# A change to a kernel

A Trainium2 kernel in Tile. Each change is traced through the code before it is run; then its result is given, and at the end why.

## The inputs

From the reference program:

~~~python
D_MODEL = 1024
BATCH = 1
SEQ = 256
DEPTH = 2
GRID_W = 64
CTX_LEN = 256
N_HEADS = 8
N_KV_HEADS = 2
HEAD_DIM = 128
Q_PER_KV = N_HEADS // N_KV_HEADS
ROPE_THETA = 10000.0
Q_BLOCK = 128
GLA_HEADS = 4
GLA_DK = D_MODEL // 2 // GLA_HEADS
GLA_DV = D_MODEL // GLA_HEADS
GLA_RANK = 16
GLA_TAU = 16.0
GLA_CHUNK = 64
CONV_CH = D_MODEL
CONV_WIDTH = 31
D_FF = -(-8 * D_MODEL // (3 * 256)) * 256
ALPHA = (2.0 * DEPTH) ** 0.25
BETA = (8.0 * DEPTH) ** -0.25
NORM_EPS = 1e-6
ATT_Q = N_HEADS * HEAD_DIM
ATT_KV = N_KV_HEADS * HEAD_DIM
GLA_K = GLA_HEADS * GLA_DK
GLA_V = GLA_HEADS * GLA_DV
N_BRANCH = 3
MEM_SPLITS = (ATT_KV, ATT_KV, GLA_K, GLA_V, 2 * GLA_RANK)
REST_SPLITS = (ATT_Q, GLA_K, GLA_V, 2 * CONV_CH, N_BRANCH * D_MODEL)
MEM_COLS = sum(MEM_SPLITS)
IN_COLS = MEM_COLS + sum(REST_SPLITS)
kernel_name = 'hybrid_gla_conformer_gqa_diffusion_trunk'
_drawn_inputs = setup_inputs
def setup_inputs(seed: int = 0) -> dict:
    key = jax.random.key(seed)
    ks = jax.random.split(key, 27)
    def nrm(i, shape, scale):
        return jax.random.normal(ks[i], shape, jnp.float32) * scale
    D = D_MODEL
    L = DEPTH
    return {
        'x': nrm(0, (BATCH, SEQ, D), 1.0),
        'c': nrm(1, (BATCH, D), 1.0),
        'ctx': nrm(2, (BATCH, CTX_LEN, D), 1.0),
        'c_ctx': nrm(3, (D,), 1.0),
        'w_ada': nrm(4, (L, D, 6 * D), 0.3 * D ** -0.5),
        'b_ada': nrm(5, (L, 6 * D), 0.02),
        'w_in': nrm(6, (L, D, IN_COLS), D ** -0.5),
        'q_norm': 1.0 + nrm(7, (L, HEAD_DIM), 0.02),
        'k_norm': 1.0 + nrm(8, (L, HEAD_DIM), 0.02),
        'w_att_o': nrm(9, (L, ATT_Q, D), ATT_Q ** -0.5),
        'gla_w_a2': nrm(10, (L, 2, GLA_RANK, GLA_K), GLA_RANK ** -0.5),
        'gla_b_a': nrm(11, (L, 2, GLA_K), 0.5),
        'gla_norm': 1.0 + nrm(12, (L, GLA_DV), 0.02),
        'w_gla_o': nrm(13, (L, GLA_V, D), GLA_V ** -0.5),
        'conv_w_dw': nrm(14, (L, CONV_WIDTH, 1, CONV_CH), CONV_WIDTH ** -0.5),
        'conv_b_dw': nrm(15, (L, CONV_CH), 0.02),
        'conv_ln_g': 1.0 + nrm(16, (L, CONV_CH), 0.02),
        'conv_ln_b': nrm(17, (L, CONV_CH), 0.02),
        'w_conv_o': nrm(18, (L, CONV_CH, D), CONV_CH ** -0.5),
        'w_out': nrm(19, (L, D, D), BETA * D ** -0.5),
        'ln1_g': 1.0 + nrm(20, (L, D), 0.02),
        'ln1_b': nrm(21, (L, D), 0.02),
        'w_ff_gate': nrm(22, (L, D, D_FF), D ** -0.5),
        'w_ff_up': nrm(23, (L, D, D_FF), D ** -0.5),
        'w_ff_down': nrm(24, (L, D_FF, D), BETA * D_FF ** -0.5),
        'ln2_g': 1.0 + nrm(25, (L, D), 0.02),
        'ln2_b': nrm(26, (L, D), 0.02),
    }
def setup_inputs(seed=0):
    import zlib
    import numpy as np
    out = dict(_drawn_inputs(seed))
    spreads = {}
    factors = {'ctx': 8.0,
     'c_ctx': 8.0,
     'b_ada': 6.691,
     'q_norm': 8.0,
     'k_norm': 8.0,
     'w_att_o': 7.242,
     'gla_w_a2': 8.0,
     'gla_b_a': 8.0,
     'gla_norm': 28.108,
     'conv_b_dw': 8.0,
     'conv_ln_g': 29.324,
     'conv_ln_b': 28.357}
    for name, (base, spread) in spreads.items():
        noise = np.random.default_rng([zlib.crc32(name.encode()), seed]).standard_normal(out[name].shape)
        drawn = base * np.exp(spread * noise) if base else spread * noise
        out[name] = jnp.asarray(drawn.astype(out[name].dtype))
    for name, factor in factors.items():
        out[name] = (out[name] * factor).astype(out[name].dtype)
    return out
~~~

## The kernel

This version passes the check below. Parts that the changes do not touch are left out, as marked.

~~~python
import math
import numpy as np
import concourse.bacc as bacc
import concourse.bass as bass
import concourse.tile as tile
from concourse import mybir
from concourse.bass_utils import run_bass_kernel_spmd
from concourse.masks import make_identity
F32 = mybir.dt.float32
F32R = mybir.dt.float32r
U8 = mybir.dt.uint8
BF16 = mybir.dt.bfloat16
AF = mybir.ActivationFunctionType
ALU = mybir.AluOpType
AX = mybir.AxisListType
DEPTH = 2
D = 1024
KC = 8
NH = 8
HD = 128
GH = 4
CW = 31
DFF = 2816
FC = DFF // 128
ALPHA = (2.0 * DEPTH) ** 0.25
EPS = 1e-6
QSCALE = 128 ** -0.5
CONV_LAG = (2500, 2500)
NX_GLU, NX_FF = 2, 3
LEVELS = (1, 2, 4, 8, 16, 32, 64)
OFF = {1: 0, 2: 256, 4: 384, 8: 448, 16: 480, 32: 496, 64: 504, 128: 508}
NSUM = 510
FM_KG, FM_QG, FM_R, FM_GA, FM_GG, FM_GATE = 0, 4, 8, 16, 24, 32
C_TAP, C_CB, C_CG, C_CBETA, C_BA, C_GN, C_QN, C_KN, NCOL = 0, 248, 256, 264, 272, 280, 282, 283, 284
def cap(t, off, dims):
    a = t[:]
    return bass.AP(tensor=a.tensor, offset=a.offset + off, ap=[list(a.ap[0])] + [list(d) for d in dims])
def win(y, sel, off):
    return cap(y, sel.start * 271 + off, [[271, sel.stop - sel.start], [1, 256]])
class Trunk:
    BUFS = dict(hl=32, y=8, qt=8, kv=2, g=6, raw=3, whi=3, wlo=2, t4=4, tA=3, tB=5, pt=2, S=4, h1=4, sm=32, st=6,
                mc=3, half=1, cacc=1, jk=1)
    def __init__(self, nc, tc, I, O, pool, psum, cpool):
        self.nc, self.tc, self.I, self.O = nc, tc, I, O
        self.pool, self.psum, self.cpool = pool, psum, cpool
        self.n = 0
        self.fenced = self.lastmm = None
        self.bg = []
    def nm(self, s):
        self.n += 1
        return f"{s}_{self.n}"
    def T(self, tag, shape, dt=F32, name=None):
        return self.pool.tile(shape, dt, tag=tag, bufs=self.BUFS[tag], name=self.nm(name or tag))
    def PS(self, tag, shape=(128, 512)):
        return self.psum.tile(list(shape), F32, tag=tag, bufs=dict(mm=4, tr=2, sd=2)[tag], name=self.nm(tag))
    def step(self, n=1):
        for _ in range(n):
            for g in self.bg[:2]:
                try:
                    next(g)
                except StopIteration:
                    self.bg.remove(g)
    def rstd(self, out, in_, mul, add, n):
        nc = self.nc
        t = self.T("sm", [128, 4])
        if mul is None:
            nc.gpsimd.tensor_scalar(out=t[:, :n], in0=in_, scalar1=add, scalar2=None, op0=ALU.add)
        else:
            nc.gpsimd.tensor_scalar(out=t[:, :n], in0=in_, scalar1=mul, scalar2=add, op0=ALU.mult, op1=ALU.add)
        nc.gpsimd.tensor_tensor(out=out, in0=t[:, :n], in1=self.mhalf.to_broadcast([128, n]), op=ALU.pow)
    def split(self, hi, lo, src, eng=None):
        nc = self.nc
        nc.scalar.activation(out=hi, in_=src, func=AF.Copy)
        (eng or nc.vector).tensor_tensor(out=lo, in0=src, in1=hi.bitcast(F32), op=ALU.subtract)
    def wload(self, src, n=1024):
        nc, tc = self.nc, self.tc
        with tc.high_priority(offset=3000):
            raw = self.T("raw", [128, 1024])
            nc.sync.dma_start(out=raw[:, :n], in_=src)
            hi = self.T("whi", [128, 1024], F32R)
            lo = self.T("wlo", [128, 1024], F32R)
            self.split(hi[:, :n], lo[:, :n], raw[:, :n])
        return hi, lo
    def mm(self, *a, **k):
        i = self.nc.tensor.matmul(*a, **k)
        if self.fenced is not None:
            self.tc.add_manual_dep(i.ins, self.fenced, mybir.DependencyInfo(
                mybir.DependencyClass.NoSync, mybir.DependencyReason.DATA), reason="order")
            self.fenced = None
        self.lastmm = i.ins.name
    def fence(self):
        self.fenced = self.lastmm
    def mm3(self, ps, w, xs, first, last):
        (wh, wl), (xh, xl) = w, xs
        mm = self.mm
        mm(ps, wh, xh, start=first, stop=False)
        mm(ps, wh, xl, start=False, stop=False)
        mm(ps, wl, xh, start=False, stop=last)
    def fm(self, src, ps, mov, m=128):
        hi, lo = self.wload(src, KC * m)
        for k in range(KC):
            s = slice(k * m, (k + 1) * m)
            self.mm3(ps, (hi[:, s], lo[:, s]), mov[k], k == 0, k == KC - 1)
    def tm(self, srcs, stat, tiles, ncol=512, pss=None):
        pss = [self.PS("mm") for _ in tiles]
        nk = 2 * len(srcs)
        for j, src in enumerate(srcs):
            hi, lo = self.wload(src, 2 * ncol)
            for i, t in enumerate(tiles):
                for kk in range(2):
                    k = 2 * j + kk
                    s = slice(kk * ncol, (kk + 1) * ncol)
                    xh, xl = stat(t, k)
                    mm = self.mm
                    o = pss[i][:, :ncol]
                    mm(o, xh, hi[:, s], start=(k == 0), stop=False)
                    mm(o, xh, lo[:, s], start=False, stop=False)
                    mm(o, xl, hi[:, s], start=False, stop=(k == nk - 1))
            self.step()
        return pss
    def consts(self):
        nc, I, cp = self.nc, self.I, self.cpool
        def C(name, shape, dt=F32):
            return cp.tile(shape, dt, name=name)
# ... lines 125 to 137 left out
    def load_consts(self):
        nc, I = self.nc, self.I
        mf = self.T("t4", [128, len(LEVELS), 128], name="mf")
        nc.sync.dma_start(out=mf, in_=I["masks"])
        nc.vector.tensor_copy(self.masks, mf)
    def layer_consts(self, l):
        nc, I = self.nc, self.I
        cols = self.cpool.tile([128, NCOL], F32, tag="cols", bufs=1, name=self.nm("cols"))
# ... lines 146 to 150 left out
        nc.sync.dma_start(out=qk, in_=I["qknorm"][l].unsqueeze(0).to_broadcast([128, 2, 128]))
        cs = self.T("tB", [128, 2, 2, 128], name="cs")
        nc.sync.dma_start(out=cs, in_=I["cossin"])
        self.rope = [self.T("tA", [128, 2, 2, 128], name="rope") for _ in range(2)]
# ... lines 155 to 158 left out
    def silu_c(self):
        nc = self.nc
        c = self.T("tB", [128, KC, 32])
        nc.sync.dma_start(out=c, in_=self.I["cc"])
        t = self.T("tB", [128, KC, 32])
        nc.scalar.activation(out=t, in_=c, func=AF.Tanh, scale=0.5)
        nc.vector.tensor_scalar(out=t, in0=t, scalar1=0.5, scalar2=0.5, op0=ALU.mult, op1=ALU.add)
        nc.vector.tensor_tensor(out=self.sc, in0=t, in1=c, op=ALU.mult)
    def ada_gen(self, l, r, res):
        nc, I = self.nc, self.I
        ps = self.PS("mm")
        for k in range(KC):
            for hf in range(2):
# ... lines 172 to 174 left out
                for g in range(2):
                    gg = 2 * hf + g
                    nc.tensor.matmul(ps[32 * gg:32 * gg + 32, :], self.sc[:, k, :], raw[:, g * 512:(g + 1) * 512],
                                     start=(k == 0), stop=(k == KC - 1))
            yield
        b = self.T("tB", [128, 512])
        nc.sync.dma_start(out=b, in_=I["b_ada"][l, r])
        m = self.T("tB", [128, 512])
        nc.vector.tensor_tensor(out=m, in0=ps, in1=b, op=ALU.add)
        tr = self.PS("tr", (128, 4, 128))
# ... lines 185 to 205 left out
        yield
    def stats(self, st):
        nc = self.nc
        mv = self.T("sm", [128, 2])
        nc.vector.bn_aggr(out=mv, in_=st)
        rs = self.T("sm", [128, 1])
        self.rstd(rs, mv[:, 1:2], None, EPS, 1)
        return mv, rs
    def modulate(self, xn, s, shc, scc, h, col):
        nc = self.nc
        for k2 in range(0, KC, 2):
# ... lines 217 to 221 left out
            for kk in range(2):
# ... lines 223 to 225 left out
                nc.scalar.activation(out=hi[:, a], in_=tr[:, kk, :], func=AF.Identity,
                                     scale=scc[:, k:k + 1], bias=shc[:, k:k + 1])
                t = self.T("h1", [128, 256], name="mt")
                nc.vector.tensor_scalar(out=t, in0=tr[:, kk, :], scalar1=scc[:, k:k + 1], scalar2=shc[:, k:k + 1],
                                        op0=ALU.mult, op1=ALU.add)
                nc.vector.tensor_tensor(out=lo[:, a], in0=t, in1=hi[:, a].bitcast(F32), op=ALU.subtract)
    def k_proc(self, t, ps, rope):
        nc = self.nc
        ss = self.T("sm", [128, 2])
        for v in range(2):
            jk = self.T("jk", [128, 128], BF16)
            nc.scalar.activation(out=jk, in_=ps[:, v * 128:(v + 1) * 128], func=AF.Square,
                                 accum_out=ss[:, v:v + 1])
        rk = self.T("sm", [128, 2])
        self.rstd(rk, ss, 1.0 / HD, EPS, 2)
        nc.scalar.activation(out=self.v[:, t, :], in_=ps[:, 256:512], func=AF.Copy)
        kn = self.T("h1", [128, 2, 128], name="kn")
        nc.vector.tensor_tensor(out=kn, in0=ps[:, :256].rearrange("p (v d) -> p v d", v=2),
                                in1=rk.unsqueeze(2).to_broadcast([128, 2, 128]), op=ALU.mult)
        if rope:
            kr = self.T("h1", [128, 2, 128], name="kr")
            self.roped(kn, kr, self.rope[1][:, t], 2, nc.gpsimd)
            kn = kr
        tr = self.PS("tr", (128, 2, 128))
        for v in range(2):
            nc.tensor.transpose(tr[:, v, :], kn[:, v, :], self.ident)
        nc.scalar.activation(out=self.kT[:, :, t * 128:(t + 1) * 128], in_=tr, func=AF.Copy,
                             scale=1.0 if rope else self.col[:, C_KN:C_KN + 1])
    def roped(self, x, c, tab, n, eng):
        eng.tensor_tensor(out=c, in0=x, in1=tab[:, 0:1, :].to_broadcast([128, n, 128]), op=ALU.mult)
        eng.tensor_tensor(out=x, in0=x, in1=tab[:, 1:2, :].to_broadcast([128, n, 128]), op=ALU.mult)
        sw = x.rearrange("p n (i two) -> p n i two", two=2)
        cw = c.rearrange("p n (i two) -> p n i two", two=2)
        eng.tensor_tensor(out=cw, in0=cw, in1=sw[:, :, :, ::-1], op=ALU.add)
    def q_proc(self, t, n, ps, rope):
        nc = self.nc
        ss = self.T("sm", [128, 4])
        for h in range(4):
            jk = self.T("jk", [128, 128], BF16)
            nc.scalar.activation(out=jk, in_=ps[:, h * 128:(h + 1) * 128], func=AF.Square,
                                 accum_out=ss[:, h:h + 1])
        sc = self.cpool.tile([128, 4], F32, tag="qsc", bufs=16, name=self.nm("qsc"))
        self.rstd(sc, ss, None, HD * EPS, 4)
        pv = ps.rearrange("p (h d) -> p h d", h=4)
        qr = self.T("tB", [128, 4, 128], name="qr")
        if rope:
            self.roped(pv, qr, self.rope[0][:, t], 4, nc.vector)
        else:
            nc.scalar.activation(out=qr, in_=pv, func=AF.Copy)
        tr = self.PS("tr", (128, 4, 128))
        for h in range(4):
            nc.tensor.transpose(tr[:, h, :], qr[:, h, :], self.ident)
        qT = self.T("qt", [128, 4, 128], name="qT")
        nc.scalar.activation(out=qT, in_=tr, func=AF.Copy, scale=1.0 if rope else self.col[:, C_QN:C_QN + 1])
        self.qT[(t, n)] = (qT, sc)
    def attend(self, st, n, oa, ntok):
        nc = self.nc
        ko = 0 if st == 0 else 256
        nk = 512 - ko
        nkc = nk // 128
        for hh in range(4):
            h = 4 * n + hh
            for tt in range(2):
                t = 2 * st + tt
                qT, sc = self.qT[(t, n)]
                ps = self.PS("sd")
                nc.tensor.matmul(ps[:, :nk], qT[:, hh, :], self.kT[:, n, ko:512], start=True, stop=True)
                mx = self.T("sm", [128, 1])
                nc.vector.tensor_reduce(out=mx, in_=ps[:, :nk], op=ALU.max, axis=AX.X)
                nb = self.T("sm", [128, 1])
                nc.vector.scalar_tensor_tensor(out=nb, in0=mx, scalar=-1.0, in1=sc[:, hh:hh + 1],
                                               op0=ALU.mult, op1=ALU.mult)
                P = self.T("tA", [128, 512], name="P")
                sm = self.T("sm", [128, 1])
                nc.scalar.activation(out=P[:, :nk], in_=ps[:, :nk], func=AF.Exp, scale=sc[:, hh:hh + 1], bias=nb,
                                     accum_out=sm)
                ri = self.T("sm", [128, 1])
                nc.vector.reciprocal(out=ri, in_=sm)
                nc.vector.tensor_scalar(out=P[:, :nk], in0=P[:, :nk], scalar1=ri, scalar2=None, op0=ALU.mult)
                tr = self.PS("tr", (128, 4, 128))
                for c in range(nkc):
                    nc.tensor.transpose(tr[:, c, :], P[:, c * 128:(c + 1) * 128], self.ident)
                pt = self.T("pt", [128, 4, 128], name="pt")
                nc.scalar.activation(out=pt[:, :nkc], in_=tr[:, :nkc, :], func=AF.Copy)
                po = self.PS("sd", (128, 128))
                for c in range(nkc):
                    nc.tensor.matmul(po, self.v[:, ko // 128 + c, n * 128:(n + 1) * 128],
                                     pt[:, c, :], start=(c == 0), stop=(c == nkc - 1))
                cpg = 512 // ntok
                hi, lo = oa[h // cpg]
                a = (h % cpg) * 256 + t * 128
                self.split(hi[:, a:a + 128], lo[:, a:a + 128], po)
            yield
    def gla_prep(self, h):
        nc = self.nc
        ea = self.T("t4", [128, 2, 512], name="ea")
        sums = [self.T("t4", [128, 2, NSUM], name="sums") for _ in range(2)]
        w2 = self.T("h1", [128, 2, 128], name="w2")
        nc.sync.dma_start(out=w2[:32], in_=self.I["w2"][self.l, h])
        for d in range(2):
            ps = self.PS("sd")
            nc.tensor.matmul(ps, w2[:32, d, :], self.glrT, start=True, stop=True)
            b = self.col[:, C_BA + d * 4 + h:C_BA + d * 4 + h + 1]
            nc.scalar.activation(out=ea[:, d, :], in_=ps, func=AF.Abs, bias=b)
            for s in range(2):
                nc.vector.tensor_scalar(out=sums[s][:, d, 0:256], in0=ps[:, s * 256:(s + 1) * 256], scalar1=b,
                                        scalar2=0.0, op0=ALU.add, op1=ALU.min)
        nc.scalar.activation(out=ea, in_=ea, func=AF.Exp, scale=-1.0)
        nc.scalar.activation(out=ea, in_=ea, func=AF.Ln, bias=1.0)
        for s in (1, 0):
            g = sums[s][:, :, 0:256]
            nc.vector.tensor_tensor(out=g, in0=g, in1=ea[:, :, s * 256:(s + 1) * 256], op=ALU.subtract)
            for lev in LEVELS:
                a, n = OFF[lev], 256 // lev
                nc.vector.tensor_tensor(out=sums[s][:, :, a + n:a + n + n // 2], in0=sums[s][:, :, a:a + n:2],
                                        in1=sums[s][:, :, a + 1:a + n:2], op=ALU.add)
            nc.scalar.activation(out=sums[s], in_=sums[s], func=AF.Exp, scale=1.0 / 16)
        return sums
    def gla_head(self, h, kq, vg, og, last):
        nc = self.nc
        W = 256
        E = self.gla_prep(h)
        yield
        X, at = {}, {}
        order = (1, 0)
        for s in order:
            X[s] = self.T("t4", [128, 4, W], name="X")
            nc.scalar.activation(out=cap(X[s], W, [[2 * W, 2], [1, W]]),
                                 in_=kq[s][:, 0:1, :].to_broadcast([128, 2, W]), func=AF.Copy)
            if last and s == 1:
                continue
            nc.vector.tensor_tensor(out=cap(X[s], 2 * W, [[-2 * W, 2], [1, W]]), in0=E[s][:, :, 0:W],
                                    in1=kq[s][:, 1:2, :].to_broadcast([128, 2, W]), op=ALU.mult)
            at[s] = self.T("h1", [128, 2, 128], name="at")
            ps = self.PS("sd", (128, 2, 128))
            for c in range(2):
                a = slice(c * 128, (c + 1) * 128)
                nc.tensor.matmul(ps[:, c, :], kq[s][:, 0, a], kq[s][:, 1, a], start=True, stop=True)
            nc.vector.tensor_tensor(out=at[s], in0=ps, in1=self.diag2.unsqueeze(1).to_broadcast([128, 2, 128]),
                                    op=ALU.mult)
        yield
        for i, lev in enumerate(LEVELS):
            nb = W // (2 * lev)
            for s in order:
                full = not (last and s == 1)
                if full:
                    ps = self.PS("sd", (128, 2, 128))
                    dims = [[2 * W + lev, 2], [1, lev]]
                    if 64 // lev > 1:
                        dims = [[2 * lev, 64 // lev]] + dims
                    if lev == 1:
                        kk = kq[s][:, 0, :]
                    else:
                        kk = self.T("h1", [128, W], name="kk")
# ... lines 380 to 401 left out
            if i % 2:
                yield
        S = {}
        for s in order:
            need = [(0, 0), (1, 1)] if s == 0 else [(0, 0), (0, 1), (1, 1), (1, 0)]
            tr = self.PS("tr", (128, 4, 128))
            for i, (d, c) in enumerate(need):
                nc.tensor.transpose(tr[:, i, :], X[s][:, 1 + 2 * d, c * 128:(c + 1) * 128], self.ident)
            kt = self.T("tB", [128, 4, 128], name="kt")
            nc.scalar.activation(out=kt[:, :len(need)], in_=tr[:, :len(need)], func=AF.Copy)
            before = {}
            if s == 0:
                before[(0, 0)], before[(1, 1)] = S[0], S[1]
            for r in range(len(need) // 2):
                up = self.PS("sd", (128, 2, 256))
                for d in range(2):
                    i = r if d == 0 else len(need) // 2 + r
                    c = need[i][1]
                    nc.tensor.matmul(up[:, d, :], kt[:, i, :], vg[s][:, c, :], start=True, stop=True)
                    new = self.T("S", [128, 256], name="S")
                    old = before.get((d, c))
                    if old is None:
                        nc.scalar.activation(out=new, in_=up[:, d, :], func=AF.Copy)
                    else:
# ... lines 426 to 431 left out
                    else:
                        S[d] = new
            yield
            if last and s == 1:
                continue
            tr = self.PS("tr", (128, 2, 2, 128))
            for c in range(2):
                a = slice(c * 128, (c + 1) * 128)
                ps = self.PS("sd")
                ops = [(at[s][:, c, :], vg[s][:, c, :])]
                for d in range(2):
                    if before.get((d, c)) is not None:
                        ops.append((X[s][:, 2 - 2 * d, a], before[(d, c)]))
                for i, (l, r) in enumerate(ops):
                    nc.tensor.matmul(ps[:, :256], l, r, start=(i == 0), stop=(i == len(ops) - 1))
                on = self.T("h1", [128, 256], name="on")
# ... lines 448 to 450 left out
                self.rstd(rs, ss, 1.0 / 256, EPS, 1)
                nc.scalar.activation(out=on, in_=ps[:, :256], func=AF.Copy, scale=rs)
                for e in range(2):
                    nc.tensor.transpose(tr[:, e, c, :], on[:, e * 128:(e + 1) * 128], self.ident)
            for e in range(2):
                o = og[2 * h + e] if not last else og[h]
                a = slice(s * W, (s + 1) * W) if not last else slice(e * W, (e + 1) * W)
                nc.scalar.activation(out=o[:, a], in_=tr[:, e].rearrange("p c t -> p (c t)"), func=AF.Copy,
                                     scale=self.hcol[:, C_GN + e:C_GN + e + 1])
            yield
    def conv_gen(self, ys, grp, ntok, hl):
        nc = self.nc
        cpg = 512 // ntok
        y = ys[grp]
        for ci in range(cpg):
            k = grp * cpg + ci
            tap = lambda t: self.hcol[:, C_TAP + k * CW + t:C_TAP + k * CW + t + 1]
            cb = self.col[:, C_CB + k:C_CB + k + 1]
            sel = slice(0, 2) if cpg == 1 else slice(ci, ci + 1)
            n = 2 if cpg == 1 else 1
            acc = self.T("cacc", [128, n, 256], name="acc")
            nc.vector.tensor_scalar(out=acc, in0=win(y, sel, 0), scalar1=tap(0), scalar2=cb,
                                    op0=ALU.mult, op1=ALU.add)
            order = [t for t in range(1, CW) if t != 15] + [15]
            for i, t in enumerate(order):
                out = win(y, sel, 15) if t == 15 else acc
                nc.vector.scalar_tensor_tensor(out=out, in0=win(y, sel, t), scalar=tap(t), in1=acc,
                                               op0=ALU.mult, op1=ALU.add)
                if i % 8 == 7:
                    yield
            yv = win(y, sel, 15)
            if k == 0:
                nc.gpsimd.tensor_copy(self.csum_v(ntok), yv)
            else:
                nc.gpsimd.tensor_tensor(out=self.csum_v(ntok), in0=self.csum_v(ntok), in1=yv, op=ALU.add)
            yield
    def csum_v(self, ntok):
        return self.csum.rearrange("p (s t) -> p s t", t=256)[:, :ntok // 256, :]
    def conv_fin(self, ys, ntok, hl):
        nc = self.nc
        cpg = 512 // ntok
        ng = KC // cpg
# ... lines 493 to 545 left out
    def post_load(self, t, xsrc):
        u = [self.T("hl", [128, 512], name="u") for _ in range(2)]
        for n in range(2):
            self.nc.sync.dma_start(out=u[n], in_=xsrc[t][:, n * 512:(n + 1) * 512])
        return u, self.T("st", [128, 2, 6])
    def post_a(self, us, n, ps, fs, gate):
        nc = self.nc
        u, st = us
        t1 = self.T("tB", [128, 512], name="pt1")
        nc.vector.scalar_tensor_tensor(out=t1, in0=ps, scalar=fs, in1=gate[:, n * 512:(n + 1) * 512], op0=ALU.mult, op1=ALU.mult)
        nc.vector.scalar_tensor_tensor(out=u[n], in0=u[n], scalar=ALPHA, in1=t1, op0=ALU.mult, op1=ALU.add)
        nc.vector.bn_stats(out=st[:, n, :], in_=u[n])
    def post_b(self, t, us, ln, xdst, nxt):
        nc = self.nc
        u, st = us
        mv, rs = self.stats(st)
        st = self.T("st", [128, 2, 6])
        for n in range(2):
            a = slice(n * 512, (n + 1) * 512)
            nc.vector.tensor_scalar(out=u[n], in0=u[n], scalar1=mv[:, 0:1], scalar2=rs,
                                    op0=ALU.subtract, op1=ALU.mult)
            nc.vector.tensor_tensor(out=u[n], in0=u[n], in1=ln[0][:, a], op=ALU.mult)
            nc.vector.tensor_tensor(out=u[n], in0=u[n], in1=ln[1][:, a], op=ALU.add)
            nc.sync.dma_start(out=xdst[t][:, a], in_=u[n])
            if nxt is not None:
                nc.vector.bn_stats(out=st[:, n, :], in_=u[n])
        if nxt is None:
            return
        mv, rs = self.stats(st)
        xn = [self.T("tB", [128, 512], name="xn") for _ in range(2)]
        for n in range(2):
            nc.vector.tensor_scalar(out=xn[n], in0=u[n], scalar1=mv[:, 0:1], scalar2=rs,
                                    op0=ALU.subtract, op1=ALU.mult)
        nxt[t] = xn
    def out_phase(self, srcs, stat, tiles, fs, l, lni, xsrc, xdst, nxt):
        nc, I = self.nc, self.I
        ln = []
        for i in range(2):
            b = self.T("t4", [128, 1024], name="lnb")
            nc.sync.dma_start(out=b, in_=I["lnrows"][l, 2 * lni + i].unsqueeze(0).to_broadcast([128, 1024]))
            ln.append(b)
        for st in range(len(tiles) // 2):
            ts = tiles[2 * st:2 * st + 2]
            gate = self.T("t4", [128, 1024], name="gate")
            nc.sync.dma_start(out=gate, in_=self.grow[2 * l + lni][st:st + 1, :].to_broadcast([128, 1024]))
            us = {t: self.post_load(t, xsrc) for t in ts}
            for n in range(2):
                pss = self.tm(srcs[n], stat, ts)
                for i, t in enumerate(ts):
                    self.post_a(us[t], n, pss[i], fs, gate)
                    if n == 1:
                        self.post_b(t, us[t], ln, xdst, nxt)
    def run(self):
        nc, tc, I, O = self.nc, self.tc, self.I, self.O
        self.consts()
        xn = {}
        for t in range(4):
            x = [self.T("hl", [128, 512], name="x0") for _ in range(2)]
            st = self.T("st", [128, 2, 6])
            for n in range(2):
                nc.sync.dma_start(out=x[n], in_=I["x"][t][:, n * 512:(n + 1) * 512])
                nc.vector.bn_stats(out=st[:, n, :], in_=x[n])
            mv, rs = self.stats(st)
            for n in range(2):
                nc.vector.tensor_scalar(out=x[n], in0=x[n], scalar1=mv[:, 0:1], scalar2=rs, op0=ALU.subtract,
                                        op1=ALU.mult)
            xn[t] = x
# ... lines 613 to 617 left out
        for _ in self.ada_gen(0, 0, mod):
# ... lines 619 to 625 left out
    def layer(self, l, xn, mod, x0, x1, x2, mgd):
        nc, tc, I = self.nc, self.tc, self.I
        last = l == DEPTH - 1
        tiles = [0, 1] if last else [0, 1, 2, 3]
        ntok = 128 * len(tiles)
        cpg = 512 // ntok
        ng = KC // cpg
        self.l = l
        self.layer_consts(l)
        ada = []
        def step(n=1):
            if ada:
                try:
                    next(ada[0])
                except StopIteration:
                    ada.pop(0)
            self.step(n)
        def movs(units):
            return [(units[k // cpg][0][:, (k % cpg) * ntok:(k % cpg + 1) * ntok],
                     units[k // cpg][1][:, (k % cpg) * ntok:(k % cpg + 1) * ntok])
                    for k in range(len(units) * cpg)]
        def group(src, g, mov, sl=None):
            ps = self.PS("mm")
            for ci in range(cpg):
                if sl is None:
                    self.fm(src(g * cpg + ci), ps[:, ci * ntok:(ci + 1) * ntok], mov)
                else:
                    self.fm(src(g * cpg + ci), ps[:, sl], [(a[:, sl], b[:, sl]) for a, b in mov])
                step()
            return ps
        def staged(first, total, prep, body):
            if last:
                prep(0)
                for g in range(total):
                    body(g, slice(0, 512), None)
                return
            for st in range(2):
                prep(st)
                for g in range(first):
                    sl = slice(st * 256, st * 256 + 256)
                    body(g, sl, sl)
            for g in range(first, total):
                body(g, slice(0, 512), None)
        def pair(tag="hl"):
            return self.T(tag, [128, 512], F32R, name="hi"), self.T(tag, [128, 512], F32R, name="lo")
        wfm = lambda base: (lambda c: I["wfm"][l, base + c])
        h = [pair() for _ in range(KC)]
        mc = mod.pop((l, 0))
        def prep1(s):
            self.modulate([xn.pop(2 * s), xn.pop(2 * s + 1)], s, mc[:, s * 16:s * 16 + 8],
                          mc[:, s * 16 + 8:s * 16 + 16], lambda k: h[k], lambda k: s * 256)
        hx = [(a[:, :ntok], b[:, :ntok]) for a, b in h]
        stat = lambda t, k: (h[k][0][:, t * 128:(t + 1) * 128], h[k][1][:, t * 128:(t + 1) * 128])
        ys = []
        hl_cv = []
        self.csum = self.cpool.tile([128, 512], F32, tag="csum", bufs=1, name=self.nm("csum"))
        def glu(g, sl, only):
            pg = group(wfm(FM_GG), g, hx, only)
            ss = slice(sl.start // 256, sl.stop // 256)
            v = lambda t: t.rearrange("p (s t) -> p s t", t=256)[:, ss, :]
            th = self.T("tA", [128, 512], name="gth")
            nc.scalar.activation(out=th[:, sl], in_=pg[:, sl], func=AF.Tanh, scale=0.5)
            pa = group(wfm(FM_GA), g, hx, only)
            if len(ys) <= g:
                y = self.T("y", [128, 557], name="y")
                nc.gpsimd.memset(cap(y, 0, [[271, 3], [1, 15]]), 0.0)
                ys.append(y)
            nc.vector.scalar_tensor_tensor(out=win(ys[g], ss, 15), in0=v(th), scalar=1.0, in1=v(pa),
                                           op0=ALU.add, op1=ALU.mult)
            if sl.stop == 512:
                with tc.high_priority(offset=-CONV_LAG[l]):
                    for _ in self.conv_gen(ys, g, ntok, hl_cv):
                        pass
        staged(NX_GLU, ng, prep1, glu)
        if last:
            prep1(1)
        self.kT = self.T("kv", [128, 2, 512], name="kT")
        self.v = self.T("kv", [128, 4, 256], name="v")
        pss = self.tm([I["wkv"][l, j] for j in range(4)], stat, [0, 1, 2, 3])
        for t in range(4):
            self.k_proc(t, pss[t], t < 2)
        pg = self.PS("mm")
        self.fm(I["wglr"][l], pg[:32, :], h, m=32)
        self.glrT = self.cpool.tile([32, 512], F32, tag="glrT", bufs=1, name=self.nm("glrT"))
        nc.scalar.activation(out=self.glrT, in_=pg[:32, :], func=AF.Copy)
        og = [self.T("qt", [128, 512], name="og") for _ in range(ng)]
        heads = []
        def gla_in(hd):
            self.fence()
            kq = [self.T("g", [128, 2, 256], name="kq") for s in range(2)]
            vg = [self.T("g", [128, 2, 256], name="vg") for s in range(2)]
            ps = self.PS("mm")
            self.fm(I["wfm"][l, FM_KG + hd], ps, h)
            for s in range(2):
                nc.scalar.activation(out=kq[s][:, 0, :], in_=ps[:, s * 256:(s + 1) * 256], func=AF.Copy)
            step()
            ps = self.PS("mm")
            self.fm(I["wfm"][l, FM_QG + hd], ps[:, :ntok], hx)
            for s in range(ntok // 256):
                nc.scalar.activation(out=kq[s][:, 1, :], in_=ps[:, s * 256:(s + 1) * 256], func=AF.Copy, scale=QSCALE)
            step()
            pss = [self.PS("mm") for _ in range(4)]
            mm = self.mm
            for j in range(2):
                hi, lo = self.wload(I["wvg"][l, hd, j])
                for t in range(4):
                    o = pss[t][:, :256]
                    for kk in range(4):
                        k = 4 * j + kk
                        s = slice(kk * 256, (kk + 1) * 256)
                        xh, xl = stat(t, k)
                        mm(o, xh, hi[:, s], start=(k == 0), stop=False)
                        mm(o, xh, lo[:, s], start=False, stop=False)
                        mm(o, xl, hi[:, s], start=False, stop=(k == KC - 1))
                step()
            for t in range(4):
                nc.scalar.activation(out=vg[t // 2][:, t % 2, :], in_=pss[t][:, :256], func=AF.Copy)
            g = self.gla_head(hd, kq, vg, og, last)
            self.bg.append(g)
            heads.append(g)
        attn = []
        gla_in(0)
        self.qT = {}
        oa = [pair() for _ in range(ng)]
        for n in range(2):
            pss = self.tm([I["wq"][l, n, j] for j in range(4)], stat, tiles)
            for i, t in enumerate(tiles):
                self.q_proc(t, n, pss[i], t < 2)
            for st in range(ntok // 256):
                a = self.attend(st, n, oa, ntok)
                self.bg.append(a)
                attn.append(a)
        def branch(i, src, wy, gates, mid=None):
            mov = movs(src)
            out = []
            for g in range(ng):
                if mid and g == ng // 2:
                    mid()
                if gates is None:
                    pg = group(wfm(FM_GATE + 8 * (0, 2, 1)[i]), g, hx)
                    th = self.T("tA", [128, 512], name="tg")
                    nc.scalar.activation(out=th, in_=pg, func=AF.Tanh, scale=0.5)
                else:
                    th = gates[g]
                if i:
                    old = self.T("pt", [128, 512], name="mgold")
                    nc.sync.dma_start(out=old, in_=mgd[i - 1][g])
                py = group(lambda c: I["wbr"][l, wy, c], g, mov)
                p = self.T("tB", [128, 512], name="mgp")
                nc.vector.scalar_tensor_tensor(out=p, in0=th, scalar=1.0, in1=py, op0=ALU.add, op1=ALU.mult)
                if i:
                    nc.gpsimd.tensor_tensor(out=p, in0=p, in1=old, op=ALU.add)
                if i < 2:
                    nc.sync.dma_start(out=mgd[i][g], in_=p)
                else:
                    hi, lo = pair()
                    self.split(hi, lo, p)
                    out.append((hi, lo))
            return out
        def finish(gens):
            while any(g in self.bg for g in gens):
                self.step()
        gla_in(1)
        finish(attn)
        ada.append(self.ada_gen(l, 1, mod))
        fin = self.conv_fin(ys, ntok, hl_cv)
        self.bg.append(fin)
        def mid():
            finish(heads[:1])
            gla_in(2)
        branch(0, oa, 0, None, mid)
        finish(heads[:2])
        gla_in(3)
        ada.append(self.ada_gen(l, 2, mod))
        finish([fin])
        branch(1, hl_cv, 2, None)
        sg = []
        for g in range(ng):
            pg = group(wfm(FM_GATE + 8), g, hx)
            th = self.T("y", [128, 557], name="sg")
            tv = cap(th, 0, [[1, 512]])
            nc.scalar.activation(out=tv, in_=pg, func=AF.Tanh, scale=0.5)
            sg.append(tv)
        finish(heads)
        while ada:
            step()
        ogs = []
        for g in range(ng):
            pr = group(wfm(FM_R), g, hx)
            th = self.T("tA", [128, 512], name="rth")
            nc.scalar.activation(out=th, in_=pr, func=AF.Tanh, scale=0.5)
            nc.vector.scalar_tensor_tensor(out=th, in0=th, scalar=1.0, in1=pr, op0=ALU.add, op1=ALU.mult)
            nc.vector.tensor_tensor(out=th, in0=th, in1=og[g], op=ALU.mult)
            hi, lo = pair()
            self.split(hi, lo, th)
            ogs.append((hi, lo))
        mg = branch(2, ogs, 1, sg)
        def tok(units):
            def f(t, k):
                o = (k % cpg) * ntok + t * 128
                return units[k // cpg][0][:, o:o + 128], units[k // cpg][1][:, o:o + 128]
            return f
        mc, mc2 = mod.pop((l, 1)), mod.pop((l, 2))
        xm = {}
        self.out_phase([[I["wout"][l, n, j] for j in range(4)] for n in range(2)], tok(mg), tiles, 0.5, l, 0,
                       x0, x1, xm)
        h2 = [pair() for _ in range(ng)]
        def prep2(s):
            self.modulate([xm.pop(2 * s), xm.pop(2 * s + 1)], s, mc[:, s * 16 + 8:s * 16 + 16],
                          mc2[:, s * 16:s * 16 + 8], lambda k: h2[k // cpg],
                          lambda k: (k % cpg) * ntok + s * 256)
        mov = movs(h2)
        if not last:
            ada.append(self.ada_gen(l + 1, 0, mod))
        act = []
        def ffn(g, sl, only):
            pg = group(lambda c: I["wff"][l, 0, c], g, mov, only)
            th = self.T("tA", [128, 512], name="fth")
            nc.scalar.activation(out=th[:, sl], in_=pg[:, sl], func=AF.Tanh, scale=0.5)
            nc.vector.scalar_tensor_tensor(out=th[:, sl], in0=th[:, sl], scalar=1.0, in1=pg[:, sl], op0=ALU.add,
                                           op1=ALU.mult)
            pu = group(lambda c: I["wff"][l, 1, c], g, mov, only)
            nc.vector.tensor_tensor(out=th[:, sl], in0=th[:, sl], in1=pu[:, sl], op=ALU.mult)
            if len(act) <= g:
                if g < 8:
                    act.append(pair("hl"))
                elif g < 12:
                    act.append(tuple(cap(self.T("y", [128, 557], F32R), 0, [[1, 512]]) for _ in range(2)))
                elif g < 16:
                    act.append(pair("qt"))
                elif g < 18:
                    x = self.T("kv", [128, 2, 512], F32R)
                    act.append((x[:, 0, :], x[:, 1, :]))
                elif g < 21:
                    act.append(pair("g"))
                else:
                    x = self.T("t4", [128, 2, 512], F32R)
                    act.append((x[:, 0, :], x[:, 1, :]))
            hi, lo = act[g]
# ... lines 865 to 870 left out
def rope_tables():
    t = np.arange(256)
    row = (t // 64).astype(np.float32)
    col = (t % 64).astype(np.float32)
    inv = (np.float32(10000.0) ** (-np.arange(0, 64, 2, dtype=np.float32) / np.float32(64))).astype(np.float32)
    ang = np.concatenate([row[:, None] * inv, col[:, None] * inv], axis=-1).astype(np.float32)
    c, s = np.cos(ang).astype(np.float32), np.sin(ang).astype(np.float32)
    ce = np.repeat(c, 2, axis=1)
    se = np.stack([s, -s], axis=-1).reshape(256, 128)
    cs = np.stack([ce, se], axis=1).reshape(2, 128, 2, 128)
    return np.ascontiguousarray(cs.transpose(1, 0, 2, 3))
def level_masks():
    j = np.arange(128)[:, None]
    i = np.arange(128)[None, :]
    m = [((j // (2 * s) == i // (2 * s)) & (j // s != i // s)) for s in LEVELS]
    return np.ascontiguousarray(np.stack(m, axis=1).astype(np.float32))
def pack(x, c, ctx, c_ctx, w_ada, b_ada, w_in, q_norm, k_norm, w_att_o, gla_w_a2, gla_b_a, gla_norm, w_gla_o,
         conv_w_dw, conv_b_dw, conv_ln_g, conv_ln_b, w_conv_o, w_out, ln1_g, ln1_b, w_ff_gate, w_ff_up, w_ff_down,
         ln2_g, ln2_b):
    L = DEPTH
    f = lambda a: np.ascontiguousarray(a)
    def fmaj(w, m=128):
        l, k, n = w.shape
        return f(w.reshape(l, k // 128, 128, n // m, m).transpose(0, 3, 2, 1, 4).reshape(l, n // m, 128, k // 128 * m))
    def tmaj(w, n=512):
        l, k, nn = w.shape
        kk = 1024 // n
        return f(w.reshape(l, k // (128 * kk), kk, 128, nn // n, n).transpose(0, 4, 1, 3, 2, 5)
                 .reshape(l, nn // n, k // (128 * kk), 128, 1024))
    col = lambda a, n: a.reshape(L, n, 128).transpose(0, 2, 1)
    taps = conv_w_dw.reshape(L, CW, 8, 128).transpose(0, 3, 2, 1).reshape(L, 128, 8 * CW)
    cols = np.concatenate([
        taps, col(conv_b_dw, 8), col(conv_ln_g, 8), col(conv_ln_b, 8),
        gla_b_a.reshape(L, 2, 4, 128).transpose(0, 3, 1, 2).reshape(L, 128, 8),
        col(gla_norm, 2), q_norm.reshape(L, 128, 1), k_norm.reshape(L, 128, 1)], axis=2)
# ... lines 906 to 924 left out
def kernel(**inputs):
    arrays = pack(**{k: np.asarray(v) for k, v in inputs.items()})
    nc = bacc.Bacc("TRN2", target_bir_lowering=False, num_devices=1)
    I = {k: nc.dram_tensor("in_" + k, a.shape, mybir.dt.from_np(a.dtype), kind="ExternalInput").ap()
         for k, a in arrays.items()}
    O = {"out": nc.dram_tensor("out_x", (2, 128, D), F32, kind="ExternalOutput").ap()}
    with tile.TileContext(nc) as tc:
        with tc.tile_pool(name="cp", bufs=1) as cpool, tc.tile_pool(name="sb", bufs=1) as pool, \
                tc.tile_pool(name="ps", bufs=1, space=bass.MemoryType.PSUM) as psum:
            Trunk(nc, tc, I, O, pool, psum, cpool).run()
    r = run_bass_kernel_spmd(nc, [{"in_" + k: a for k, a in arrays.items()}], core_ids=[0])
    return r.results[0]["out_x"].reshape(1, 256, D)
~~~

## The check

Each version is built for the chip and then run in the instruction-level simulator with its race detector on. The run must end, and the outputs must be finite and agree with the reference within bounds. A version can fail by a data race, a semaphore race, a deadlock, NaN or inf, wrong values, a read of memory that it has not written, or a refusal by the build. The simulator fills memory that was never written with NaN and refuses most reads of bytes that still belong to an earlier tile. Tile gives a tile its slot at its first write; tiles of one tag take their slots in the order in which the code first writes them, while other ready work may be reordered; a deadlock over slots is found when the kernel is built.

## Change 1, to the kernel above

~~~diff
--- before.py
+++ after.py
@@ -81,11 +81,13 @@
             lo = self.T("wlo", [128, 1024], F32R)
             self.split(hi[:, :n], lo[:, :n], raw[:, :n])
         return hi, lo
+    def after(self, i, name):
+        self.tc.add_manual_dep(i.ins, name, mybir.DependencyInfo(
+            mybir.DependencyClass.NoSync, mybir.DependencyReason.DATA), reason="order")
     def mm(self, *a, **k):
         i = self.nc.tensor.matmul(*a, **k)
         if self.fenced is not None:
-            self.tc.add_manual_dep(i.ins, self.fenced, mybir.DependencyInfo(
-                mybir.DependencyClass.NoSync, mybir.DependencyReason.DATA), reason="order")
+            self.after(i, self.fenced)
             self.fenced = None
         self.lastmm = i.ins.name
     def fence(self):
@@ -318,7 +320,7 @@
             yield
     def gla_prep(self, h):
         nc = self.nc
-        ea = self.T("t4", [128, 2, 512], name="ea")
+        ea = [self.T("tB", [128, 512], name="ea") for _ in range(2)]
         sums = [self.T("t4", [128, 2, NSUM], name="sums") for _ in range(2)]
         w2 = self.T("h1", [128, 2, 128], name="w2")
         nc.sync.dma_start(out=w2[:32], in_=self.I["w2"][self.l, h])
@@ -326,30 +328,35 @@
             ps = self.PS("sd")
             nc.tensor.matmul(ps, w2[:32, d, :], self.glrT, start=True, stop=True)
             b = self.col[:, C_BA + d * 4 + h:C_BA + d * 4 + h + 1]
-            nc.scalar.activation(out=ea[:, d, :], in_=ps, func=AF.Abs, bias=b)
+            nc.scalar.activation(out=ea[d], in_=ps, func=AF.Abs, bias=b)
             for s in range(2):
                 nc.vector.tensor_scalar(out=sums[s][:, d, 0:256], in0=ps[:, s * 256:(s + 1) * 256], scalar1=b,
                                         scalar2=0.0, op0=ALU.add, op1=ALU.min)
-        nc.scalar.activation(out=ea, in_=ea, func=AF.Exp, scale=-1.0)
-        nc.scalar.activation(out=ea, in_=ea, func=AF.Ln, bias=1.0)
+        for d in range(2):
+            nc.scalar.activation(out=ea[d], in_=ea[d], func=AF.Exp, scale=-1.0)
+        for d in range(2):
+            nc.scalar.activation(out=ea[d], in_=ea[d], func=AF.Ln, bias=1.0)
         for s in (1, 0):
-            g = sums[s][:, :, 0:256]
-            nc.vector.tensor_tensor(out=g, in0=g, in1=ea[:, :, s * 256:(s + 1) * 256], op=ALU.subtract)
+            for d in range(2):
+                g = sums[s][:, d, 0:256]
+                nc.vector.tensor_tensor(out=g, in0=g, in1=ea[d][:, s * 256:(s + 1) * 256], op=ALU.subtract)
             for lev in LEVELS:
                 a, n = OFF[lev], 256 // lev
                 nc.vector.tensor_tensor(out=sums[s][:, :, a + n:a + n + n // 2], in0=sums[s][:, :, a:a + n:2],
                                         in1=sums[s][:, :, a + 1:a + n:2], op=ALU.add)
             nc.scalar.activation(out=sums[s], in_=sums[s], func=AF.Exp, scale=1.0 / 16)
         return sums
-    def gla_head(self, h, kq, vg, og, last):
+    def gla_head(self, h, kq, vg, og, last, me):
         nc = self.nc
         W = 256
         E = self.gla_prep(h)
         yield
+        while self.bg[0] is not me[0]:
+            yield
         X, at = {}, {}
         order = (1, 0)
         for s in order:
-            X[s] = self.T("t4", [128, 4, W], name="X")
+            X[s] = self.T("kv", [128, 4, W], name="X")
             nc.scalar.activation(out=cap(X[s], W, [[2 * W, 2], [1, W]]),
                                  in_=kq[s][:, 0:1, :].to_broadcast([128, 2, W]), func=AF.Copy)
             if last and s == 1:
@@ -653,10 +660,12 @@
                     self.fm(src(g * cpg + ci), ps[:, sl], [(a[:, sl], b[:, sl]) for a, b in mov])
                 step()
             return ps
-        def staged(first, total, prep, body):
+        def staged(first, total, prep, body, mid=None):
             if last:
                 prep(0)
                 for g in range(total):
+                    if g == first and mid:
+                        mid()
                     body(g, slice(0, 512), None)
                 return
             for st in range(2):
@@ -664,6 +673,8 @@
                 for g in range(first):
                     sl = slice(st * 256, st * 256 + 256)
                     body(g, sl, sl)
+            if mid:
+                mid()
             for g in range(first, total):
                 body(g, slice(0, 512), None)
         def pair(tag="hl"):
@@ -696,14 +707,26 @@
                 with tc.high_priority(offset=-CONV_LAG[l]):
                     for _ in self.conv_gen(ys, g, ntok, hl_cv):
                         pass
-        staged(NX_GLU, ng, prep1, glu)
-        if last:
-            prep1(1)
-        self.kT = self.T("kv", [128, 2, 512], name="kT")
-        self.v = self.T("kv", [128, 4, 256], name="v")
-        pss = self.tm([I["wkv"][l, j] for j in range(4)], stat, [0, 1, 2, 3])
-        for t in range(4):
-            self.k_proc(t, pss[t], t < 2)
+        attn = []
+        def qkv():
+            if last:
+                prep1(1)
+            self.kT = self.T("kv", [128, 2, 512], name="kT")
+            self.v = self.T("kv", [128, 4, 256], name="v")
+            pss = self.tm([I["wkv"][l, j] for j in range(4)], stat, [0, 1, 2, 3])
+            for t in range(4):
+                self.k_proc(t, pss[t], t < 2)
+            for n in range(2):
+                pss = self.tm([I["wq"][l, n, j] for j in range(4)], stat, tiles)
+                for i, t in enumerate(tiles):
+                    self.q_proc(t, n, pss[i], t < 2)
+                for st in range(ntok // 256):
+                    a = self.attend(st, n, oa, ntok)
+                    self.bg.append(a)
+                    attn.append(a)
+        self.qT = {}
+        oa = [pair() for _ in range(ng)]
+        staged(NX_GLU, ng, prep1, glu, qkv)
         pg = self.PS("mm")
         self.fm(I["wglr"][l], pg[:32, :], h, m=32)
         self.glrT = self.cpool.tile([32, 512], F32, tag="glrT", bufs=1, name=self.nm("glrT"))
@@ -740,21 +763,12 @@
                 step()
             for t in range(4):
                 nc.scalar.activation(out=vg[t // 2][:, t % 2, :], in_=pss[t][:, :256], func=AF.Copy)
-            g = self.gla_head(hd, kq, vg, og, last)
+            me = []
+            g = self.gla_head(hd, kq, vg, og, last, me)
+            me.append(g)
             self.bg.append(g)
             heads.append(g)
-        attn = []
         gla_in(0)
-        self.qT = {}
-        oa = [pair() for _ in range(ng)]
-        for n in range(2):
-            pss = self.tm([I["wq"][l, n, j] for j in range(4)], stat, tiles)
-            for i, t in enumerate(tiles):
-                self.q_proc(t, n, pss[i], t < 2)
-            for st in range(ntok // 256):
-                a = self.attend(st, n, oa, ntok)
-                self.bg.append(a)
-                attn.append(a)
         def branch(i, src, wy, gates, mid=None):
             mov = movs(src)
             out = []
~~~

### Trace

1. Diff, hunk by hunk.
 - `after` wraps `add_manual_dep`, and `mm` uses it.
 - `gla_prep`: `ea` becomes two `[128, 512]` tiles of tag `tB` instead of one of `t4`; Exp, Ln and the subtraction run per direction `d`.
 - `gla_head`: new argument `me`, a spin on `self.bg[0]`, and `X` moves from `t4` to `kv`.
 - `staged`: optional `mid`, before group `first`.
 - `qkv`: K, V and Q projections and the attend generators move into this `mid`; `prep1(1)` of the last layer moves too.
 - `gla_in`: a list `me` receives the generator. The old Q block is removed after `gla_in(0)`.

2. `after(self, i, name)` passes `i.ins`, `name` and the same DependencyInfo. `mm` then sets `self.fenced = None`. The recorded edge is identical. At `gla_in(0)` the fence names the last `wglr` matmul, as before; at `gla_in(1)` it names a `wvg` matmul of head 0. Both are earlier in code and need nothing from the fenced matmul, so no cycle follows.

3. Does each byte of `ea` have a writer? For d=0 and d=1, Abs writes all 512 columns of `ea[d]`; Exp and Ln rewrite all 512. The subtraction for s=1 reads columns 256:512, for s=0 columns 0:256. `sums[s][:, d, 0:256]` was written by the min operation for both s. Old and new shapes agree: `[128, 256]` on output and both inputs, all in SBUF on the Vector engine. Exp stays before Ln per tile.

4. Slot sizes. `ea[d]` is 512 × 4 = 2048 bytes, the same as `cs`, `kt` and `qr` in `tB`. `X` is 4 × 256 × 4 = 4096 bytes, equal to `kT` (2 × 512 × 4) and `v` (4 × 256 × 4). `t4` still holds 4096-byte tiles such as `gate`. No tag grows.

5. Can the `kv` tag, with two slots, deadlock? First occupants are `v` and `kT`, written in `k_proc`. The next first writes are `X[1]` and `X[0]` of head 0. If these were emitted before an attend's reads, they would still wait on release; so would a later head's `X` emitted while the older head is in the middle. The guard is `while self.bg[0] is not me[0]: yield`. In layer 0 `bg` is [a0, a1, a2, a3, head0] at most; head 0 passes only once every attend has been removed. All reads of `kT` and `v` are therefore emitted first, and none depends on head 0.
 Head 1 then spins behind head 0, whose two `X` tiles have their last reads in its final loop. Head 1 writes `X` only after removal of head 0. Two slots suffice for each trip.

6. Can the spin itself run for ever at build time? `me` is filled before the generator goes into `bg`, and the body starts only at the first `next`, so `me[0]` exists. `step` iterates over the copy `self.bg[:2]`, so the first entry always advances. With [fin, head2], `fin` advances while head 2 spins; `finish([fin])` ends, and head 2 then sees itself first. `mid` calls `finish(heads[:1])` with head 0 ahead of head 1 and `fin`. `finish(heads[:2])` likewise has heads 0 and 1 before or beside `fin`. Every loop reaches StopIteration.

7. `t4`, four slots: two `sums` per started head. At most two generators are stepped, so head0 and head1 hold 4. Head 2 can start only after one of the first two has gone, because starting needs a place in `bg[:2]`. Its `sums` come after the last reads of the finished head. `lnb` and `gate` follow `finish(heads)`. What `conv_fin` takes is not printed; beside it, at most one head is stepped, holding 2 slots where it once held 4.

8. `tB`, five slots: `gla_prep` has no yield, so the two `ea` tiles are contiguous in code and die within it. Head 1's preparation may meet head 0's `kt`, one tile read by the matmuls already emitted before its next yield. `mgp` is also completed by printed instructions without another `tB` tile. `ada_gen` and `conv_fin` may hold `tB` across yields; those lines are left out, and no printed line shows three or more held there. The suspicion stays a residual risk, not a finding.

9. Is every input of `qkv` written when it runs? Layer 0: `ng` = 8; both `prep(st)` calls and groups 0 and 1 for each half come before `mid()`, so `h` covers 512 tokens. Layer 1: `ng` = 4, `total` = 4, `first` = 2, so `mid` is reached at g=2. `prep(0)` wrote tokens 0:256, and `qkv` calls `prep1(1)` before `tm` over tiles 0..3. The glu groups use `hx`, sliced to `ntok` = 256, so they never read the second half. `self.qT`, `oa` and `attn` are bound before `staged`.

10. `hl`, 32 slots. Layer 0: `h` takes 16, the eight `x0` tiles are last read in the two preps, and `oa` takes 16 as attends write it. 16 + 16 = 32. Attends start after both preps. Layer 1: 16 + 8. The last readers of `oa` are in `branch(0, ...)`, as before.

11. `tA`, three slots: `rope` holds two until the last `k_proc` and `q_proc`. During `tm` for n=1, attends of n=0 use the other two for `P`, since the last `k_proc` has already read `rope[1]`; each `P` is closed by its transposes. From g=2 on, `gth` spans the `pa` group while attends write `P`, but by then all rope reads are emitted, so both `rope` slots become free. No `P` release needs the `gth` consumer.

12. `qt`, eight slots: layer 0 writes eight `qT` tiles; `og` first writes come late in `gla_head`, now after every attend. `qsc` has 16 buffers for 8 + 4 tiles. `h1`: spinning heads have not yet taken `at`, so only one head holds its pair, leaving two for `kk`, `on` and `w2`.

13. PSUM: `mm` 4, `tr` 2, `sd` 2. During the moved `tm`, attends use only `sd` and `tr`; the four `mm` tiles are read by `q_proc` afterwards. In glu, `pg` is read by the Tanh and `pa` by the Vector operation, neither reading anything that an attend writes. The Trainium skill says two engines in one bank and quadrant collide; separate tiles have separate banks, and Tile orders accesses within each.

14. Attends need 5 `next` calls each: 4 × 5 = 20 in layer 0, and the glu groups 2..7 give 12 steps with two generators each. Any remainder is handled by `finish(attn)` before `branch(0, oa, ...)` reads `oa`. The convolution reads `ys[g]`, untouched by the move.

15. Weighing: no certain fault appears. The riskiest new access is the first write of `X` in `kv`, closed by `while self.bg[0] is not me[0]`. A slot cycle in `tB` with unseen generators is the remaining possibility. The forecast is a pass.

Verdict before the run: it passes the check (chance of passing: 82 in 100).

### Result

The version passed the check.

## Why change 1 passed

A near version deadlocked:

~~~text
DeadlockException: Deadlock detected!
Tile cols_2111_10167 (needed by I-10168, InstDMACopy from kernel.py::146) is waiting for a slot of tag 'cols' of pool 'cp' (bufs=1); all of that tag's slots are held by cols_49_240.
Tile ea_764_3315 (needed by I-3322, InstActivation from kernel.py::329) is waiting for a slot of tag 't4' of pool 'sb' (bufs=4); all of that tag's slots are held by X_719_3051, X_722_3059, sums_710_2984, sums_711_2985.
Tile sd_777_3391 (needed by I-3394, InstMatmult from kernel.py::384) is waiting for a slot of tag 'sd' of pool 'ps' (bufs=2); all of that tag's slots are held by sd_768_3320, sd_769_3325.
[cut]
~~~

From that version to this one (the hunks that bear on the fault; one other is left out):

~~~diff
--- before.py
+++ after.py
@@ -319,5 +321,5 @@
     def gla_prep(self, h):
         nc = self.nc
-        ea = self.T("t4", [128, 2, 512], name="ea")
+        ea = [self.T("tB", [128, 512], name="ea") for _ in range(2)]
         sums = [self.T("t4", [128, 2, NSUM], name="sums") for _ in range(2)]
         w2 = self.T("h1", [128, 2, 128], name="w2")
@@ -327,13 +329,16 @@
             nc.tensor.matmul(ps, w2[:32, d, :], self.glrT, start=True, stop=True)
             b = self.col[:, C_BA + d * 4 + h:C_BA + d * 4 + h + 1]
-            nc.scalar.activation(out=ea[:, d, :], in_=ps, func=AF.Abs, bias=b)
+            nc.scalar.activation(out=ea[d], in_=ps, func=AF.Abs, bias=b)
             for s in range(2):
                 nc.vector.tensor_scalar(out=sums[s][:, d, 0:256], in0=ps[:, s * 256:(s + 1) * 256], scalar1=b,
                                         scalar2=0.0, op0=ALU.add, op1=ALU.min)
-        nc.scalar.activation(out=ea, in_=ea, func=AF.Exp, scale=-1.0)
-        nc.scalar.activation(out=ea, in_=ea, func=AF.Ln, bias=1.0)
+        for d in range(2):
+            nc.scalar.activation(out=ea[d], in_=ea[d], func=AF.Exp, scale=-1.0)
+        for d in range(2):
+            nc.scalar.activation(out=ea[d], in_=ea[d], func=AF.Ln, bias=1.0)
         for s in (1, 0):
-            g = sums[s][:, :, 0:256]
-            nc.vector.tensor_tensor(out=g, in0=g, in1=ea[:, :, s * 256:(s + 1) * 256], op=ALU.subtract)
+            for d in range(2):
+                g = sums[s][:, d, 0:256]
+                nc.vector.tensor_tensor(out=g, in0=g, in1=ea[d][:, s * 256:(s + 1) * 256], op=ALU.subtract)
             for lev in LEVELS:
                 a, n = OFF[lev], 256 // lev
@@ -342,13 +347,15 @@
             nc.scalar.activation(out=sums[s], in_=sums[s], func=AF.Exp, scale=1.0 / 16)
         return sums
-    def gla_head(self, h, kq, vg, og, last):
+    def gla_head(self, h, kq, vg, og, last, me):
         nc = self.nc
         W = 256
         E = self.gla_prep(h)
         yield
+        while self.bg[0] is not me[0]:
+            yield
         X, at = {}, {}
         order = (1, 0)
         for s in order:
-            X[s] = self.T("t4", [128, 4, W], name="X")
+            X[s] = self.T("kv", [128, 4, W], name="X")
             nc.scalar.activation(out=cap(X[s], W, [[2 * W, 2], [1, W]]),
                                  in_=kq[s][:, 0:1, :].to_broadcast([128, 2, W]), func=AF.Copy)
@@ -757,5 +764,7 @@
             for t in range(4):
                 nc.scalar.activation(out=vg[t // 2][:, t % 2, :], in_=pss[t][:, :256], func=AF.Copy)
-            g = self.gla_head(hd, kq, vg, og, last)
+            me = []
+            g = self.gla_head(hd, kq, vg, og, last, me)
+            me.append(g)
             self.bg.append(g)
             heads.append(g)
~~~

The place most likely to break is the overlap of two GLA heads: `step` advances `self.bg[:2]`, so the next head's `gla_prep` is emitted while the current head is mid-way.

In the near version `ea`, both `sums` and both `X` shared the four `t4` slots. The message shows them full with `X_719`, `X_722`, `sums_710` and `sums_711`, likely head 0's, while `ea_764` of the next `gla_prep` waits. Its two matmul outputs, likely `sd_768` and `sd_769`, fill both `sd` slots, because the Abs that reads them cannot write `ea`. The older head's matmul needs `sd_777`, and only its progress frees `t4`. That closes the cycle. The `cols` entry is downstream.

Here `ea` is allocated with `self.T("tB", [128, 512], name="ea")` and `X` with `self.T("kv", [128, 4, W], name="X")`. Two overlapping heads then need 2 + 2 `sums` slots of `t4`, exactly four, so the Abs and the min operations that read the two `sd` tiles can run and release them.

`kv` has two slots, one head's worth of `X`. `while self.bg[0] is not me[0]: yield` delays the next head's `X` until the older head has left `bg`. The build without that loop is not run. The deciding rule, a slot held until its tile's last access has finished, fits the message and the code's order.

On a chip. No chip run of this version is shown, and a pass in the simulator leaves that open.

The trace in hindsight. The forecast was right. Step 7 decided it by counting two `sums` per started head against four `t4` slots; step 5 added the `kv` guard.

Step 3 is false in "Old and new shapes agree": the old subtraction covered `[128, 2, 256]`.

Step 5 is false in "[a0, a1, a2, a3, head0] at most". The n=1 `tm` gives four steps and the layer 0 glu groups from 2 on give twelve; attends finish at the sixth, before head 0 is appended. The most attends queued is four, never with a head. Layer 1's also end before head 0, so the loop never waits on an attend; it holds a head behind an older head, or behind `fin` where that is first in `bg`.

Step 8 left `tB` open on the unprinted lines of `ada_gen` and `conv_fin`, and step 7 left `conv_fin`'s `t4` use; the pass settles both for slot deadlock.

To carry over. When generators are interleaved by a scheduler such as `step`, count each shared tag's slots for the maximum overlap, and follow any waiting write back to the PSUM tiles that its unread inputs hold.
